# A change to a kernel

A Trainium2 kernel in Tile for eight cores. Each change is traced through the code before it is run; then its result is given, and at the end why.

## The inputs

From the reference program:

~~~python
D_MODEL = 1024
BATCH = 1
SEQ = 512
DEPTH = 2
N_A_LAYERS = DEPTH // 2
N_B_LAYERS = DEPTH - N_A_LAYERS
N_HEADS = 16
HEAD_DIM = 64
N_KV_GROUPS = 4
HEADS_PER_GROUP = N_HEADS // N_KV_GROUPS
D_FF = 4 * D_MODEL
CONV_WIDTH = 3
CMP_BLOCK = 32
CMP_STRIDE = 16
SEL_BLOCK = 64
SEL_TOP_N = 16
WINDOW = 512
PHI_HIDDEN = 256
N_BUCKETS = 32
MAX_DISTANCE = 128
Q_BLOCK = 128
EPS = 1e-6
NEG_INF = -1e30
FORCED_SCORE = 1e9
kernel_name = "yoco_shortconv_nsa_hybrid"
_drawn_inputs = setup_float32
def setup_float32(seed: int = 0) -> dict:
    key = jax.random.key(0)
    ks = jax.random.split(key, 22)
    f32 = jnp.float32
    D, H, G, dh = D_MODEL, N_HEADS, N_KV_GROUPS, HEAD_DIM
    def nrm(k, shape, scale):
        return jax.random.normal(k, shape, f32) * scale
    return {
        "x": nrm(ks[0], (BATCH, SEQ, D), 1.0),
        "rel_bias": nrm(ks[1], (N_BUCKETS, H), 0.5),
        "norm_mix": 1.0 + nrm(ks[2], (DEPTH, D), 0.1),
        "norm_mlp": 1.0 + nrm(ks[3], (DEPTH, D), 0.1),
        "mlp_w1": nrm(ks[4], (DEPTH, D, D_FF), D ** -0.5),
        "mlp_w2": nrm(ks[5], (DEPTH, D_FF, D), 0.5 * D_FF ** -0.5),
        "a_w_in": nrm(ks[6], (N_A_LAYERS, D, 3 * D), D ** -0.5),
        "a_conv_w": nrm(ks[7], (N_A_LAYERS, CONV_WIDTH, D), CONV_WIDTH ** -0.5),
        "a_w_out": nrm(ks[8], (N_A_LAYERS, D, D), D ** -0.5),
        "kv_norm": 1.0 + nrm(ks[9], (D,), 0.1),
        "w_kv": nrm(ks[10], (D, 6 * G * dh), D ** -0.5),
        "cmp_pe_k": nrm(ks[11], (CMP_BLOCK, dh), 0.1),
        "cmp_pe_v": nrm(ks[12], (CMP_BLOCK, dh), 0.1),
        "phi_k_w1": nrm(ks[13], (CMP_BLOCK * dh, PHI_HIDDEN), (CMP_BLOCK * dh) ** -0.5),
        "phi_k_w2": nrm(ks[14], (PHI_HIDDEN, dh), PHI_HIDDEN ** -0.5),
        "phi_v_w1": nrm(ks[15], (CMP_BLOCK * dh, PHI_HIDDEN), (CMP_BLOCK * dh) ** -0.5),
        "phi_v_w2": nrm(ks[16], (PHI_HIDDEN, dh), PHI_HIDDEN ** -0.5),
        "b_w_qg": nrm(ks[17], (N_B_LAYERS, D, H * dh + 3 * H), D ** -0.5),
        "b_w_o": nrm(ks[18], (N_B_LAYERS, H * dh, D), (H * dh) ** -0.5),
        "final_norm": 1.0 + nrm(ks[19], (D,), 0.1),
    }
def setup_float32(seed=0):
    import zlib
    import numpy as np
    out = dict(_drawn_inputs(seed))
    spreads = {}
    factors = {'kv_norm': 3.348, 'cmp_pe_k': 8.0, 'cmp_pe_v': 3.63}
    for name, (base, spread) in spreads.items():
        noise = np.random.default_rng([zlib.crc32(name.encode()), seed]).standard_normal(out[name].shape)
        drawn = base * np.exp(spread * noise) if base else spread * noise
        out[name] = __import__('jax').numpy.asarray(drawn.astype(out[name].dtype))
    for name, factor in factors.items():
        out[name] = (out[name] * factor).astype(out[name].dtype)
    return out
def setup_inputs():
    return {k: jnp.asarray(v).astype(jnp.bfloat16) for k, v in setup_float32(0).items()}
~~~

## The kernel

This version passes the check below.

~~~python
import math
from contextlib import ExitStack
import ml_dtypes
import numpy as np
import concourse.bass as bass
from concourse import mybir
BF = mybir.dt.bfloat16
F32 = mybir.dt.float32
AF = mybir.ActivationFunctionType
ALU = mybir.AluOpType
AX = mybir.AxisListType
E = mybir.EngineType
GROUPS = [list(range(8))]
ALL = ("core_a", "core_b", "hbm")
EPS = 1e-6
NEG = -1e30
ORDER = """
"""
def input_shard_spec():
    return {
        "rel_bias": (None, ALL),
        "mlp_w1": (None, None, ALL),
        "mlp_w2": (None, ALL, None),
        "a_conv_w": (None, None, ALL),
        "a_w_out": (None, ALL, None),
    }
def _bucket(d):
    f = np.float32
    logd = np.log(np.maximum(d, 1).astype(f) / f(16))
    large = 16 + (logd / f(math.log(128 / 16)) * f(16)).astype(np.int32)
    return np.where(d < 16, d, np.minimum(large, 31))
def _const_tables():
    bf = ml_dtypes.bfloat16
    i = np.arange(128)
    mats = np.zeros((128, 3, 128), np.float32)
    mats[i, 0, i] = 1
    mats[i, 1, 127 - i] = 1
    mats[i, 2, (i + 64) % 128] = 1
    onehot = np.zeros((32, 512), np.float32)
    d = 511 - np.arange(512)
    onehot[_bucket(d), np.arange(512)] = 1
    any_mask = (i >= 31).astype(np.float32).reshape(128, 1)
    return mats.astype(bf), onehot.astype(bf), any_mask
def kernel(tc, ins, outs):
    nc = tc.nc
    mats_np, onehot_np, any_np = _const_tables()
    mats_d = nc.inline_tensor(mats_np)
    onehot_d = nc.inline_tensor(onehot_np)
    any_d = nc.inline_tensor(any_np)
    scratch = nc.dram_tensor("bias_vec", [2, 1024], BF, kind="Internal")
    with (
        tc.sbuf_pool(name="w", bufs=1) as wp,
        tc.sbuf_pool(name="act", bufs=1) as ap,
        tc.sbuf_pool(name="tmp", bufs=1) as tp,
        tc.psum_pool(name="ps", bufs=1) as pp,
        ExitStack() as stack,
    ):
        gate_of = {}
        landing = {}
        for nm in ("rs0_0", "rs0_1", "m0_0", "m0_1", "m1_0", "m1_1", "fin_0", "fin_1"):
            landing[nm] = ap.tile([128, 8, 256], BF, name=nm + "_in")
        for nm in ("x1_0", "x1_1", "x2_0", "x2_1", "x3_0", "x3_1"):
            landing[nm] = ap.tile([128, 8, 8, 32], BF, name=nm + "_in")
        for nm in ("o_0", "o_1"):
            landing[nm] = ap.tile([128, 8, 32], BF, name=nm + "_in")
        cc = stack.enter_context(
            tc.collective(replica_groups=GROUPS, shared_outs=[t[:] for t in landing.values()], sems=len(landing))
        )
        sem_of = dict(zip(landing, cc.sems))
        def exchange(nm, in_, **pat):
            out = landing[nm]
            inc = cc.remote_dma_broadcast_einops(out[:], in_, remote_sem=sem_of[nm], **pat)
            trig = cc.last_trigger
            cc.wait_inc(sem_of[nm], inc, acquire=[out[:]])
            return out, trig
        nc.scalar.preload_act_table_set("natural_log_exp_and_others")
        pid_s = nc.sync.partition_id()
        pid_v = nc.vector.partition_id()
        mats = wp.tile([128, 3, 128], BF, name="mats")
        nc.scalar.dma_start(out=mats[:], in_=mats_d[:])
        src = [ap.tile([128, 8, 8, 32], BF, name=f"src{h}") for h in range(2)]
        x_tok2 = [t[:].rearrange("p a b c -> p (a b c)").rearrange("p (a b) -> p a b", a=2) for t in src]
        x_tok = [x_tok2[c // 2][:, c % 2, :] for c in range(4)]
        def load_x(c):
            nc.sync.dma_start(out=x_tok[c], in_=ins["x"][0, c * 128 : (c + 1) * 128, :])
        load_x(0)
        vrow = wp.tile([48, 128], BF, name="vrow")
        cwrow = wp.tile([3, 128], BF, name="cwrow")
        nc.scalar.dma_start(out=vrow[0:16, :], in_=ins["norm_mix"].rearrange("l (k p) -> (l k) p", p=128))
        nc.scalar.dma_start(out=cwrow[:], in_=ins["a_conv_w"][0])
        load_x(1)
        early = wp.tile([128, 8192], BF, name="early")
        w_in = early[:, 0:3072].rearrange("p (k c f) -> p k c f", k=8, c=3)
        w_out = early[:, 3072:4096]
        xT = [early[:, 4096 + 2048 * h : 6144 + 2048 * h].rearrange("p (k t) -> p k t", k=8) for h in range(2)]
        phi1 = early[:].rearrange("p (j f) -> p j f", j=32)
        w_in_flat = early[:, 0:3072].rearrange("p (k f) -> p k f", k=8)
        w_in_src = ins["a_w_in"][0].rearrange("(k p) f -> p k f", p=128)
        for part in (2, 1, 0):
            nc.sync.dma_start(out=w_in[:, :, part, :], in_=w_in_src[:, :, bass.ds(pid_s * 128 + part * 1024, 128)])
        nc.sync.dma_start(out=w_out, in_=ins["a_w_out"][0])
        load_x(2)
        load_x(3)
        nc.sync.dma_start(out=vrow[16:32, :], in_=ins["norm_mlp"].rearrange("l (k p) -> (l k) p", p=128))
        nc.sync.dma_start(out=vrow[32:40, :], in_=ins["kv_norm"].rearrange("(k p) -> k p", p=128))
        nc.sync.dma_start(out=vrow[40:48, :], in_=ins["final_norm"].rearrange("(k p) -> k p", p=128))
        rb = wp.tile([32, 2], BF, name="rb")
        nc.sync.dma_start(out=rb[:], in_=ins["rel_bias"][:, :])
        onehot = wp.tile([32, 512], BF, name="onehot")
        nc.sync.dma_start(out=onehot[:], in_=onehot_d[:])
        w12 = [wp.tile([128, 8192], BF, name=f"w12_{l}") for l in range(2)]
        w1 = [t[:, 0:4096].rearrange("p (k f) -> p k f", k=8) for t in w12]
        w2 = [t[:, 4096:8192].rearrange("p (k f) -> p k f", k=4) for t in w12]
        w_o = w12[0][:].rearrange("p (k f) -> p k f", k=8)
        wq = wp.tile([128, 8, 128], BF, name="wq")
        wkv = wp.tile([128, 8, 390], BF, name="wkv")
        wk, wr, wv = wkv[:, :, 0:128], wkv[:, :, 128:256], wkv[:, :, 256:390]
        phi2k = wp.tile([128, 2, 2, 64], BF, name="phi2k")
        phi2v = wp.tile([128, 2, 64], BF, name="phi2v")
        w1_src = [ins["mlp_w1"][l].rearrange("(k p) f -> p k f", p=128) for l in range(2)]
        w2_src = [ins["mlp_w2"][l].rearrange("(k p) f -> p k f", p=128) for l in range(2)]
        wo_src = ins["b_w_o"][0].rearrange("(k p) f -> p k f", p=128)
        kv_src = ins["w_kv"].rearrange("(k p) f -> p k f", p=128)
        qg_src = ins["b_w_qg"][0].rearrange("(k p) f -> p k f", p=128)
        phi_src = [ins[nm].rearrange("(j d) h -> d j h", d=64) for nm in ("phi_k_w1", "phi_v_w1")]
        grp = (pid_s // 2) * 64
        def behind(d, gate):
            tc.add_manual_dep(
                d.ins, gate.ins.name,
                mybir.DependencyInfo(mybir.DependencyClass.Sync, mybir.DependencyReason.DATA),
                reason="bulk transfer behind an exchange",
            )
        def load(out, in_, gate=None):
            d = nc.sync.dma_start(out=out, in_=in_)
            if gate is not None:
                behind(d, gate)
        def load_w1(l, qs, gate=None):
            for q in qs:
                load(w1[l][:, 2 * q : 2 * q + 2, :], w1_src[l][:, 2 * q : 2 * q + 2, :], gate)
        def load_w2(l, qs, gate=None):
            for q in qs:
                load(w2[l][:, q, :], w2_src[l][:, q, :], gate)
        def load_q(gate):
            load(wq[:], qg_src[:, :, bass.ds(pid_s * 128, 128)], gate)
        def load_kv(parts, gate):
            for lo, part in parts:
                load(wkv[:, :, lo : lo + 64], kv_src[:, :, bass.ds(grp + part * 256, 64)], gate)
        def load_gates(gate):
            load(wkv[:, :, 384:390], qg_src[:, :, bass.ds(pid_s * 6 + 1024, 6)], gate)
        def load_phi(i, gate):
            for q in range(4):
                load(phi1[64 * i : 64 * i + 64, 8 * q : 8 * q + 8, :], phi_src[i][:, 8 * q : 8 * q + 8, :], gate)
        def load_phi2(gate):
            for dup in range(2):
                load(phi2k[:, :, dup, :], ins["phi_k_w2"].rearrange("(m p) d -> p m d", p=128), gate)
            load(phi2v[:], ins["phi_v_w2"].rearrange("(m p) d -> p m d", p=128), gate)
        def load_wo(qs, gate):
            for q in qs:
                load(w_o[:, q, :], wo_src[:, q, :], gate)
        load_w1(0, (0, 1))
        anym = wp.tile([128, 1], F32, name="anym")
        nc.sync.dma_start(out=anym[:], in_=any_d[:])
        perow = wp.tile([32, 128], BF, name="perow")
        nc.sync.dma_start(out=perow[:, 0:64], in_=ins["cmp_pe_k"][:, :])
        nc.sync.dma_start(out=perow[:, 64:128], in_=ins["cmp_pe_v"][:, :])
        load_w1(0, (2,))
        eps = wp.tile([128, 1], F32, name="eps")
        nc.vector.memset(eps[:], EPS)
        ones_f = wp.tile([128, 128], F32, name="ones_f")
        nc.vector.memset(ones_f[:], 1.0)
        ones_b = wp.tile([128, 128], BF, name="ones_b")
        nc.vector.memset(ones_b[:], 1.0)
        vpad = ap.tile([128, 514], BF, name="vpad")
        nc.vector.memset(vpad[:, 0:2], 0.0)
        uvec = wp.tile([2, 1024], BF, name="uvec")
        nc.vector.memset(uvec[:, 512:1024], NEG)
        warm = wp.tile([128, 512], BF, name="warm")
        nc.gpsimd.memset(warm[:], 0.0)
        ident, anti, swap = mats[:, 0, :], mats[:, 1, :], mats[:, 2, :]
        ident_f = wp.tile([128, 128], F32, name="ident_f")
        vcol = wp.tile([128, 48], F32, name="vcol")
        vcolb = wp.tile([128, 48], BF, name="vcolb")
        cwc = wp.tile([128, 3], F32, name="cwc")
        gq = wp.tile([128, 8], BF, name="gq")
        g_mix = [vcol[:, 8 * l : 8 * l + 8] for l in range(2)]
        g_mlp = [vcol[:, 16 + 8 * l : 24 + 8 * l] for l in range(2)]
        g_kv, g_fin = vcol[:, 32:40], vcol[:, 40:48]
        gb_mix = [vcolb[:, 8 * l : 8 * l + 8] for l in range(2)]
        dconv = wp.tile([128, 3, 128], BF, name="dconv")
        dfin = wp.tile([128, 8, 128], BF, name="dfin")
        Wt = wp.tile([128, 2, 512], BF, name="Wt")
        Cb = wp.tile([128, 2, 4, 31], F32, name="Cb")
        peT = wp.tile([128, 32], F32, name="peT")
        hank = wp.tile([128, 2, 896], BF, name="hank")
        ss = ap.tile([128, 4], F32, name="ss")
        rcol = ap.tile([128, 4], F32, name="rcol")
        R = ap.tile([128, 512], F32, name="R")
        R2 = ap.tile([128, 512], F32, name="R2")
        gT = [ap.tile([128, 256], BF, name=f"gT{h}") for h in range(2)]
        xown = [ap.tile([128, 8, 32], BF, name=f"xown{h}") for h in range(2)]
        hidden = [ap.tile([128, 4, 256], BF, name=f"hidden{h}") for h in range(2)]
        qT = ap.tile([128, 512], BF, name="qT")
        qS = ap.tile([128, 512], BF, name="qS")
        kT = ap.tile([128, 512], BF, name="kT")
        blk = ap.tile([128, 32, 31], BF, name="blk")
        vt = ap.tile([128, 4, 128], BF, name="vt")
        gate = ap.tile([128, 4, 3, 2], F32, name="gate")
        rs_all = ap.tile([128, 4, 3, 2], F32, name="rs_all")
        hid = ap.tile([128, 4, 31], BF, name="hid")
        kc = ap.tile([128, 31], BF, name="kc")
        oT = [ap.tile([128, 256], BF, name=f"oT{h}") for h in range(2)]
        xb_t = {(l, h): ap.tile([128, 8, 32], BF, name=f"xb{l}_{h}") for l in (1, 3) for h in range(2)}
        xf_t = {(l, h): ap.tile([128, 8, 32], F32, name=f"xf{l}_{h}") for l in (1, 2, 3) for h in range(2)}
        rsq_t = {(l, h): ap.tile([128, 32], F32, name=f"rsq{l}_{h}") for l in (1, 3) for h in range(2)}
        ops, D = {}, {}
        def view(t):
            return t[:].rearrange("p k t -> p (k t)")
        def bcast_m(r):
            return r[:].unsqueeze(1).to_broadcast([128, 8, 32])
        tmp_shapes = {
            "junk": ([128, 1024], BF, 2),
            "lncol": ([128, 1], F32, 2),
            "dgr": ([128, 128], F32, 2),
            "u1": ([128, 256], BF, 2),
            "cr": ([128, 256], BF, 2),
            "sq": ([128, 8, 32], BF, 2),
            "lnb": ([128, 32], F32, 2),
            "rl": ([128, 256], BF, 3),
            "scl": ([128, 8, 32], F32, 2),
            "rr": ([128, 32], F32, 2),
            "xn": ([128, 8, 32], BF, 2),
            "gn": ([128, 2, 6], F32, 2),
            "ge": ([128, 2, 6], F32, 2),
            "sb": ([128, 512], F32, 3),
            "nm": ([128, 1], F32, 4),
            "p": ([128, 512], BF, 4),
            "pt": ([128, 512], BF, 4),
            "hn": ([128, 32], F32, 2),
            "he": ([128, 32], F32, 2),
            "st": ([128, 4, 31], F32, 1),
            "mxc": ([128, 4], F32, 1),
            "pc": ([128, 4, 31], BF, 1),
            "cf": ([128, 6], F32, 2),
            "ob": ([128, 3, 2, 64], BF, 2),
            "lnf": ([128, 1], F32, 2),
            "rf": ([128, 1], F32, 2),
        }
        free = {nm: [tp.tile(s, d, name=f"{nm}{i}") for i in range(n)] for nm, (s, d, n) in tmp_shapes.items()}
        mm_banks = [pp.tile([128, 512], F32, name=f"mm{i}") for i in range(3)]
        free["mm"] = [b[:, o : o + 256] for o in (0, 256) for b in mm_banks]
        free["sp"] = [pp.tile([128, 512], F32, name=f"sp{i}") for i in range(2)]
        free["oo"] = [pp.tile([128, 512], F32, name=f"oo{i}") for i in range(2)]
        tp_bank = pp.tile([128, 1024], BF, name="tpb")
        free["tp"] = [tp_bank[:, o : o + 512] for o in (0, 512)]
        def get(nm):
            assert free[nm], f"no free {nm}"
            return free[nm].pop(0)
        def put(nm, t):
            free[nm].append(t)
        def t_warm(n):
            wps = get("sp")
            for _ in range(n):
                nc.tensor.matmul(wps[:], warm[:, 0:128], warm[:], start=True, stop=True)
            put("sp", wps)
            yield
        def t_ident():
            nc.vector.tensor_copy(ident_f[:], ident)
            yield
        def t_gains():
            vps = get("tp")
            nc.tensor.transpose(vps[:, 0:16], vrow[0:16, :], ident[0:16, 0:16])
            yield
            nc.vector.tensor_copy(vcol[:, 0:16], vps[:, 0:16])
            put("tp", vps)
            yield
        def t_gains_late():
            vps = get("tp")
            nc.tensor.transpose(vps[:, 0:48], vrow[:], ident[0:48, 0:48])
            yield
            nc.vector.tensor_copy(vcol[:, 16:48], vps[:, 16:48])
            yield
            nc.vector.tensor_copy(vcolb[:], vps[:, 0:48])
            put("tp", vps)
            yield
        def t_conv_weights():
            cps = get("tp")
            nc.tensor.transpose(cps[:, 0:3], cwrow[:], ident[0:3, 0:3])
            yield
            nc.vector.tensor_copy(cwc[:], cps[:, 0:3])
            put("tp", cps)
            yield
            for j in range(3):
                nc.gpsimd.tensor_scalar(out=dconv[:, j, :], in0=ident, scalar1=cwc[:, j : j + 1], scalar2=None, op0=ALU.mult)
            yield
        def t_fold(w, gcol, lo, hi, ks=range(8)):
            for k in ks:
                nc.vector.tensor_scalar(out=w[:, k, lo:hi], in0=w[:, k, lo:hi], scalar1=gcol[:, k : k + 1], scalar2=None, op0=ALU.mult)
                yield
        def t_fold_act(w, gcol, lo, hi, ks):
            for k in ks:
                nc.scalar.activation(w[:, k, lo:hi], w[:, k, lo:hi], AF.Copy, scale=gcol[:, k : k + 1])
                yield
        def t_fold_q():
            nc.vector.tensor_scalar(out=gq[:], in0=gb_mix[1], scalar1=0.125, scalar2=None, op0=ALU.mult)
            yield
            for lo in (0, 64):
                nc.vector.tensor_tensor(
                    out=wq[:, :, lo : lo + 64], in0=wq[:, :, lo : lo + 64], in1=gq[:].unsqueeze(2).to_broadcast([128, 8, 64]), op=ALU.mult
                )
                yield
            nc.vector.tensor_tensor(
                out=wkv[:, :, 384:390], in0=wkv[:, :, 384:390], in1=gb_mix[1].unsqueeze(2).to_broadcast([128, 8, 6]), op=ALU.mult
            )
            yield
        def t_transpose(c):
            for kh in range(2):
                ps = get("tp")
                for k in range(4):
                    kk = 4 * kh + k
                    nc.tensor.transpose(ps[:, k * 128 : (k + 1) * 128], x_tok[c][:, kk * 128 : (kk + 1) * 128], ident)
                yield
                nc.vector.tensor_copy(
                    xT[c // 2][:, 4 * kh : 4 * kh + 4, (c % 2) * 128 : (c % 2) * 128 + 128], ps[:].rearrange("p (k t) -> p k t", k=4)
                )
                put("tp", ps)
                yield
        def t_stats(c):
            junk = get("junk")
            nc.scalar.activation(junk[:], x_tok[c], AF.Square, accum_out=ss[:, c : c + 1])
            put("junk", junk)
            yield
            ln = get("lncol")
            nc.scalar.activation(ln[:], ss[:, c : c + 1], AF.Ln, scale=1.0 / 1024, bias=eps[:])
            yield
            nc.scalar.activation(rcol[:, c : c + 1], ln[:], AF.Exp, scale=-0.5)
            put("lncol", ln)
            yield
        def t_bcast(h):
            rp = get("mm")
            for c in (2 * h, 2 * h + 1):
                dg = get("dgr")
                nc.vector.tensor_scalar(out=dg[:], in0=ident_f[:], scalar1=rcol[:, c : c + 1], scalar2=None, op0=ALU.mult)
                yield
                nc.tensor.matmul(rp[:, (c % 2) * 128 : (c % 2) * 128 + 128], ones_f[:], dg[:], start=True, stop=True)
                put("dgr", dg)
                yield
            cols = slice(h * 256, h * 256 + 256)
            nc.scalar.activation(R2[:, cols], rp[:], AF.Square)
            yield
            nc.scalar.activation(R[:, cols], rp[:], AF.Copy)
            put("mm", rp)
            yield
        def t_in(h, part):
            ps = get("mm")
            for k in range(8):
                nc.tensor.matmul(ps[:], w_in[:, k, part, :], xT[h][:, k, :], start=k == 0, stop=k == 7)
            D["in", h, part] = ps
            yield
        def t_conv(h):
            cols = slice(h * 256, (h + 1) * 256)
            u1 = get("u1")
            nc.vector.tensor_tensor(out=u1[:], in0=D["in", h, 2][:], in1=R2[:, cols], op=ALU.mult)
            put("mm", D["in", h, 2])
            yield
            nc.vector.tensor_tensor(out=vpad[:, 2 + h * 256 : 258 + h * 256], in0=D["in", h, 1][:], in1=u1[:], op=ALU.mult)
            put("mm", D["in", h, 1])
            put("u1", u1)
            yield
            cv = get("mm")
            for j in range(3):
                nc.tensor.matmul(cv[:], dconv[:, j, :], vpad[:, h * 256 + j : h * 256 + j + 256], start=j == 0, stop=j == 2)
            yield
            cr = get("cr")
            nc.vector.tensor_tensor(out=cr[:], in0=cv[:], in1=R[:, cols], op=ALU.mult)
            put("mm", cv)
            yield
            nc.vector.tensor_tensor(out=gT[h][:], in0=D["in", h, 0][:], in1=cr[:], op=ALU.mult)
            put("mm", D["in", h, 0])
            put("cr", cr)
            yield
        def evict_partial(h, ps, m):
            out = src[h][:, :, m, :]
            in_ = ps[:].rearrange("p (s t) -> p s t", s=8)
            if m % 2:
                nc.scalar.activation(out, in_, AF.Copy)
            else:
                nc.vector.tensor_copy(out, in_)
        def scatter(h, name):
            return exchange(name, src[h][:].rearrange("p s m t -> p s (m t)"), rearrange="R p S f -> S p R f")[1]
        def t_out0(h):
            for m in range(8):
                ps = get("mm")
                nc.tensor.matmul(ps[:], w_out[:, m * 128 : (m + 1) * 128], gT[h][:], start=True, stop=True)
                yield
                evict_partial(h, ps, m)
                put("mm", ps)
                yield
            gate_of["rs0", h] = scatter(h, f"rs0_{h}")
            yield
        def t_xown():
            for h in range(2):
                nc.vector.tensor_copy(xown[h][:], xT[h][:, :, bass.ds(pid_v * 32, 32)])
                yield
        def reduce(name):
            ps = get("mm")
            for r in range(8):
                nc.tensor.matmul(ps[:], ident, landing[name][:, r, :], start=r == 0, stop=r == 7)
            return ps
        def send_raw(l, h, ps, resid):
            xb, xf = xb_t[l, h], xf_t[l, h]
            nc.vector.tensor_tensor(out=view(xb), in0=ps[:], in1=resid, op=ALU.add)
            yield
            gate_of[l, h] = exchange(f"x{l}_{h}", xb[:], repeat="R p k t -> S p k R t")[1]
            yield
            nc.vector.tensor_tensor(out=view(xf), in0=ps[:], in1=resid, op=ALU.add)
            put("mm", ps)
            yield
        def t_x1(h):
            ps = reduce(f"rs0_{h}")
            yield
            yield from send_raw(1, h, ps, view(xown[h]))
        def sumsq_ln(xt, dt=F32):
            sq = get("sq")
            nc.scalar.activation(view(sq), view(xt), AF.Square)
            yield
            ps = get("mm")
            for k in range(8):
                nc.tensor.matmul(ps[:, 0:32], ones_b[:], sq[:, k, :], start=k == 0, stop=k == 7)
            put("sq", sq)
            yield
            ln = get("lnb")
            nc.scalar.activation(ln[:], ps[:, 0:32], AF.Ln, scale=1.0 / 1024, bias=eps[:])
            put("mm", ps)
            yield
            return ln
        def t_rsq(l, h):
            ln = yield from sumsq_ln(xf_t[l, h])
            nc.scalar.activation(rsq_t[l, h][:], ln[:], AF.Exp, scale=-1.0)
            put("lnb", ln)
            yield
        def t_up(l, h):
            xall = landing[f"x{2 * l + 1}_{h}"]
            for m in range(4):
                ps = get("mm")
                for k in range(8):
                    nc.tensor.matmul(ps[:], w1[l][:, k, m * 128 : (m + 1) * 128], xall[:, k, :, :], start=k == 0, stop=k == 7)
                yield
                rl = get("rl")
                nc.scalar.activation(rl[:], ps[:], AF.Relu)
                put("mm", ps)
                yield
                nc.vector.tensor_tensor(out=hidden[h][:, m, :], in0=rl[:], in1=rl[:], op=ALU.mult)
                put("rl", rl)
                yield
        def t_down(l, h):
            for m in range(8):
                ps = get("mm")
                for k in range(4):
                    nc.tensor.matmul(ps[:], w2[l][:, k, m * 128 : (m + 1) * 128], hidden[h][:, k, :], start=k == 0, stop=k == 3)
                yield
                evict_partial(h, ps, m)
                put("mm", ps)
                yield
            gate_of["m", l, h] = scatter(h, f"m{l}_{h}")
            yield
        def add_scaled(ps, l, h, y):
            t = get("scl")
            nc.vector.tensor_tensor(out=t[:], in0=ps[:].rearrange("p (k t) -> p k t", k=8), in1=bcast_m(rsq_t[l, h]), op=ALU.mult)
            put("mm", ps)
            yield
            nc.vector.tensor_tensor(out=view(y), in0=view(t), in1=view(xf_t[l, h]), op=ALU.add)
            put("scl", t)
            yield
        def t_bias_vector():
            ups = get("sp")
            nc.tensor.matmul(ups[0:2, :], rb[:], onehot[:], start=True, stop=True)
            yield
            nc.scalar.activation(uvec[:, 0:512], ups[0:2, :], AF.Copy)
            put("sp", ups)
            yield
            nc.sync.dma_start(out=scratch[:, :], in_=uvec[:])
            sa = scratch.ap()
            nc.sync.dma_start(out=hank[:], in_=bass.AP(sa.tensor, 0, [[1, 128], [1024, 2], [1, 896]]))
            yield
        def t_bias_tables():
            for hh in range(2):
                wps2 = get("sp")
                nc.tensor.matmul(wps2[:], anti, hank[:, hh, 0:512], start=True, stop=True)
                yield
                nc.scalar.activation(Wt[:, hh, :], wps2[:], AF.Copy)
                put("sp", wps2)
                yield
            cps = get("mm")
            for hh in range(2):
                for qt in range(4):
                    o = (hh * 4 + qt) * 31
                    c0 = 415 - 128 * qt
                    nc.tensor.matmul(cps[:, o : o + 31], anti, hank[:, hh, c0 : c0 + 481 : 16], start=True, stop=True)
            yield
            nc.scalar.activation(Cb[:].rearrange("p a b c -> p (a b c)"), cps[:, 0:248], AF.Copy)
            put("mm", cps)
            yield
        def t_pe():
            peps = get("tp")
            nc.tensor.transpose(peps[:, 0:32], perow[:], ident[0:32, 0:32])
            yield
            nc.scalar.activation(peT[:], peps[:, 0:32], AF.Copy)
            put("tp", peps)
            yield
        def t_x2(h):
            ps = reduce(f"m0_{h}")
            yield
            x2f = xf_t[2, h]
            yield from add_scaled(ps, 1, h, x2f)
            ln = yield from sumsq_ln(x2f)
            rr = get("rr")
            nc.scalar.activation(rr[:], ln[:], AF.Exp, scale=-0.5)
            put("lnb", ln)
            yield
            xn = get("xn")
            nc.vector.tensor_tensor(out=xn[:], in0=x2f[:], in1=bcast_m(rr), op=ALU.mult)
            put("rr", rr)
            yield
            gate_of[2, h] = exchange(f"x2_{h}", xn[:], repeat="R p k t -> S p k R t")[1]
            put("xn", xn)
            yield
        def proj(h, w):
            ps = get("mm")
            for k in range(8):
                nc.tensor.matmul(ps[:], w[:, k, :], landing[f"x2_{h}"][:, k, :, :], start=k == 0, stop=k == 7)
            return ps
        def t_q(h):
            cols = slice(h * 256, (h + 1) * 256)
            ps = proj(h, wq)
            yield
            nc.scalar.activation(qT[:, cols], ps[:], AF.Copy)
            put("mm", ps)
            yield
            ps = get("mm")
            nc.tensor.matmul(ps[:], swap, qT[:, cols], start=True, stop=True)
            yield
            nc.scalar.activation(qS[:, cols], ps[:], AF.Copy)
            put("mm", ps)
            yield
        def t_k(h):
            cols = slice(h * 256, (h + 1) * 256)
            ps = proj(h, wk)
            yield
            nc.vector.tensor_copy(kT[:, cols], ps[:])
            put("mm", ps)
            yield
        def t_v(h):
            ps = get("sp")
            for c in range(2):
                for k in range(8):
                    nc.tensor.matmul(ps[:, c * 134 : c * 134 + 134], landing[f"x2_{h}"][:, k, 4 * c : 4 * c + 4, :], wv[:, k, :], start=k == 0, stop=k == 7)
            yield
            pv = ps[:, 0:268].rearrange("p (c f) -> p c f", c=2)
            nc.scalar.activation(vt[:, 2 * h : 2 * h + 2, :], pv[:, :, 0:128], AF.Copy)
            yield
            gn = get("gn")
            nc.vector.tensor_scalar(out=gn[:], in0=pv[:, :, 128:134], scalar1=-1.0, scalar2=60.0, op0=ALU.mult, op1=ALU.min)
            put("sp", ps)
            yield
            ge = get("ge")
            nc.scalar.activation(ge[:], gn[:], AF.Exp)
            put("gn", gn)
            yield
            nc.vector.tensor_scalar(out=ge[:], in0=ge[:], scalar1=1.0, scalar2=None, op0=ALU.add)
            yield
            nc.vector.reciprocal(
                gate[:, 2 * h : 2 * h + 2, :, :].rearrange("p c b h -> p c h b"), ge[:].rearrange("p c (h b) -> p c h b", h=2)
            )
            put("ge", ge)
            yield
            if h == 0:
                nc.vector.tensor_scalar(out=gate[:, 0, 0, :], in0=gate[:, 0, 0, :], scalar1=anym[:], scalar2=None, op0=ALU.mult)
                yield
        def t_r(h):
            ps = proj(h, wr)
            yield
            raw = ps[:].rearrange("p (n j) -> p n j", j=16)
            n1 = 16 if h == 0 else 15
            n2 = 15 if h == 0 else 16
            b0 = 16 * h
            pe1 = peT[:, 0:16].unsqueeze(1).to_broadcast([128, n1, 16])
            pe2 = peT[:, 16:32].unsqueeze(1).to_broadcast([128, n2, 16])
            nc.vector.tensor_tensor(out=blk[:, 0:16, b0 : b0 + n1].rearrange("p j n -> p n j"), in0=raw[:, 0:n1, :], in1=pe1, op=ALU.add)
            yield
            s2 = 1 if h == 0 else 0
            d2 = 0 if h == 0 else 15
            nc.vector.tensor_tensor(out=blk[:, 16:32, d2 : d2 + n2].rearrange("p j n -> p n j"), in0=raw[:, s2 : s2 + n2, :], in1=pe2, op=ALU.add)
            put("mm", ps)
            yield
        def t_att(qt, hh, br):
            n = qt + 1
            w = 128 * n
            half = slice(0, 64) if br == 0 else slice(64, 128)
            qsrc = qT if (hh == 0) == (br == 0) else qS
            sp = get("sp")
            nc.tensor.matmul(sp[:, 0:w], qsrc[half, qt * 128 : (qt + 1) * 128], kT[half, 0:w], start=True, stop=True)
            yield
            sb = get("sb")
            nm = get("nm")
            nc.vector.tensor_tensor_reduce(
                out=sb[:, 0:w], in0=sp[:, 0:w], in1=Wt[:, hh, 384 - 128 * qt : 512], scale=-1.0, scalar=3e38,
                op0=ALU.add, op1=ALU.min, accum_out=nm[:],
            )
            put("sp", sp)
            yield
            p = get("p")
            nc.scalar.activation(p[:, 0:w], sb[:, 0:w], AF.Exp, scale=-1.0, bias=nm[:], accum_out=rs_all[:, qt, 1 + br, hh : hh + 1])
            put("sb", sb)
            put("nm", nm)
            yield
            tps = get("tp")
            for kt in range(n):
                nc.tensor.transpose(tps[:, kt * 128 : (kt + 1) * 128], p[:, kt * 128 : (kt + 1) * 128], ident)
            put("p", p)
            yield
            pt = get("pt")
            if (qt + hh + br) % 3 == 0:
                nc.scalar.activation(pt[:, 0:w], tps[:, 0:w], AF.Copy)
            else:
                nc.vector.tensor_copy(pt[:, 0:w], tps[:, 0:w])
            put("tp", tps)
            yield
            if qt not in ops:
                ops[qt] = get("oo")
            o = ((1 + br) * 2 + hh) * 64
            for kt in range(n):
                nc.tensor.matmul(
                    ops[qt][:, o : o + 64], pt[:, kt * 128 : (kt + 1) * 128], vt[:, kt, br * 64 : br * 64 + 64], start=kt == 0, stop=kt == n - 1
                )
            put("pt", pt)
            yield
        def t_cmp_hidden(h, i):
            lo, hi = (0, 15) if h == 0 else (15, 31)
            n = hi - lo
            hp = get("sp")
            rows = slice(64 * i, 64 * i + 64)
            for m in range(2):
                o = m * n
                for j in range(32):
                    nc.tensor.matmul(hp[:, o : o + n], phi1[rows, j, m * 128 : (m + 1) * 128], blk[rows, j, lo:hi], start=j == 0, stop=j == 31)
                yield
            hn = get("hn")
            nc.vector.tensor_scalar(out=hn[:, 0 : 2 * n], in0=hp[:, 0 : 2 * n], scalar1=-1.0, scalar2=60.0, op0=ALU.mult, op1=ALU.min)
            yield
            he = get("he")
            nc.scalar.activation(he[:, 0 : 2 * n], hn[:, 0 : 2 * n], AF.Exp)
            put("hn", hn)
            yield
            nc.vector.tensor_scalar(out=he[:, 0 : 2 * n], in0=he[:, 0 : 2 * n], scalar1=1.0, scalar2=None, op0=ALU.add)
            yield
            nc.vector.reciprocal(he[:, 0 : 2 * n], he[:, 0 : 2 * n])
            yield
            nc.vector.tensor_tensor(
                out=hid[:, 2 * i : 2 * i + 2, lo:hi], in0=hp[:, 0 : 2 * n].rearrange("p (a b) -> p a b", a=2),
                in1=he[:, 0 : 2 * n].rearrange("p (a b) -> p a b", a=2), op=ALU.mult,
            )
            put("he", he)
            put("sp", hp)
            yield
        def t_cmp_k(h):
            n = 15 if h == 0 else 31
            kp = get("mm")
            for m in range(2):
                nc.tensor.matmul(kp[:, 0:n], phi2k[:, m, :, :], hid[:, m, 0:n], start=m == 0, stop=m == 1)
            yield
            nc.scalar.activation(kc[:, 0:n], kp[:, 0:n], AF.Copy)
            put("mm", kp)
            yield
            st = get("st")
            for hh in range(2):
                sc = get("sp")
                rows = slice(64 * hh, 64 * hh + 64)
                for qi in range(2):
                    qt = 2 * h + qi
                    nc.tensor.matmul(sc[:, qi * n : qi * n + n], qT[rows, qt * 128 : (qt + 1) * 128], kc[rows, 0:n], start=True, stop=True)
                yield
                nc.vector.tensor_tensor(
                    out=st[:, 2 * hh : 2 * hh + 2, 0:n], in0=sc[:, 0 : 2 * n].rearrange("p (a b) -> p a b", a=2),
                    in1=Cb[:, hh, 2 * h : 2 * h + 2, 0:n], op=ALU.add,
                )
                put("sp", sc)
                yield
            mxc = get("mxc")
            nc.vector.tensor_reduce(out=mxc[:], in_=st[:, :, 0:n], op=ALU.max, axis=AX.X)
            yield
            nc.vector.tensor_tensor(out=st[:, :, 0:n], in0=st[:, :, 0:n], in1=mxc[:].unsqueeze(2).to_broadcast([128, 4, n]), op=ALU.subtract)
            put("mxc", mxc)
            yield
            pc = get("pc")
            nc.scalar.activation(pc[:, :, 0:n], st[:, :, 0:n], AF.Exp)
            put("st", st)
            yield
            nc.vector.tensor_reduce(
                out=rs_all[:, 2 * h : 2 * h + 2, 0, :].rearrange("p q h -> p h q"), in_=pc[:, :, 0:n].rearrange("p (h q) n -> p h q n", h=2),
                op=ALU.add, axis=AX.X,
            )
            yield
            ctp = get("tp")
            for i in range(4):
                nc.tensor.transpose(ctp[0:n, i * 128 : (i + 1) * 128], pc[:, i, 0:n], ident)
            put("pc", pc)
            yield
            ct = ap.tile([n, 512], BF, name=f"ct{h}")
            nc.scalar.activation(ct[:], ctp[0:n, 0:512], AF.Copy)
            put("tp", ctp)
            D["ct", h] = ct
            yield
        def t_cmp_v(h):
            n = 15 if h == 0 else 31
            kp = get("mm")
            for m in range(2):
                nc.tensor.matmul(kp[0:n, 0:64], hid[:, 2 + m, 0:n], phi2v[:, m, :], start=m == 0, stop=m == 1)
            yield
            vc = ap.tile([n, 64], BF, name=f"vc{h}")
            nc.scalar.activation(vc[:], kp[0:n, 0:64], AF.Copy)
            put("mm", kp)
            D["vc", h] = vc
            yield
        def t_fin_q(qt):
            h = qt // 2
            op = ops[qt]
            for hh in range(2):
                i = hh * 2 + qt % 2
                nc.tensor.matmul(op[:, hh * 64 : hh * 64 + 64], D["ct", h][:, i * 128 : (i + 1) * 128], D["vc", h][:], start=True, stop=True)
            yield
            cf = get("cf")
            nc.vector.reciprocal(cf[:], rs_all[:, qt, :, :].rearrange("p a b -> p (a b)"))
            yield
            nc.vector.tensor_tensor(out=cf[:], in0=cf[:], in1=gate[:, qt, :, :].rearrange("p a b -> p (a b)"), op=ALU.mult)
            yield
            ob = get("ob")
            nc.vector.tensor_tensor(
                out=ob[:].rearrange("p a b c -> p (a b) c"), in0=op[:, 0:384].rearrange("p (a c) -> p a c", c=64),
                in1=cf[:].unsqueeze(2).to_broadcast([128, 6, 64]), op=ALU.mult,
            )
            put("cf", cf)
            put("oo", op)
            yield
            tps = get("mm")
            for br in range(3):
                nc.tensor.matmul(tps[:, 0:128], ob[:, br, :, :], ident, start=br == 0, stop=br == 2)
            put("ob", ob)
            yield
            nc.scalar.activation(oT[h][:, (qt % 2) * 128 : (qt % 2) * 128 + 128], tps[:, 0:128], AF.Copy)
            put("mm", tps)
            yield
        def t_send_o(h):
            gate_of["o", h] = exchange(f"o_{h}", oT[h][:].rearrange("p (s t) -> p s t", s=8), rearrange="R p S t -> S p R t")[1]
            yield
        def t_x3(h):
            ps = get("mm")
            for m in range(8):
                for k in range(8):
                    nc.tensor.matmul(ps[:, m * 32 : (m + 1) * 32], w_o[:, k, m * 128 : (m + 1) * 128], landing[f"o_{h}"][:, k, :], start=k == 0, stop=k == 7)
                if m % 4 == 3:
                    yield
            yield from send_raw(3, h, ps, view(xf_t[2, h]))
        def t_dfin():
            for k in range(8):
                nc.vector.tensor_scalar(out=dfin[:, k, :], in0=ident, scalar1=g_fin[:, k : k + 1], scalar2=None, op0=ALU.mult)
                yield
        def t_final(h):
            ps = reduce(f"m1_{h}")
            yield
            x4 = ap.tile([128, 8, 32], BF, name=f"x4_{h}")
            yield from add_scaled(ps, 3, h, x4)
            sq = get("sq")
            nc.scalar.activation(view(sq), view(x4), AF.Square)
            yield
            fp = get("sp")
            for q in range(4):
                rows = slice(32 * q, 32 * q + 32)
                for k in range(2):
                    kk = 2 * q + k
                    nc.tensor.matmul(fp[rows, k * 128 : (k + 1) * 128], x4[:, kk, :], dfin[:, kk, :], start=True, stop=True)
            yield
            sp = get("sp")
            for q in range(4):
                for k in range(8):
                    nc.tensor.matmul(sp[32 * q : 32 * q + 32, 0:1], sq[:, k, :], ones_b[:, 0:1], start=k == 0, stop=k == 7)
            put("sq", sq)
            yield
            ln = get("lnf")
            nc.scalar.activation(ln[:], sp[:, 0:1], AF.Ln, scale=1.0 / 1024, bias=eps[:])
            put("sp", sp)
            yield
            rf = get("rf")
            nc.scalar.activation(rf[:], ln[:], AF.Exp, scale=-0.5)
            put("lnf", ln)
            yield
            ob = ap.tile([128, 256], BF, name=f"fin{h}")
            nc.vector.tensor_scalar(out=ob[:], in0=fp[:, 0:256], scalar1=rf[:], scalar2=None, op0=ALU.mult)
            put("sp", fp)
            put("rf", rf)
            yield
            exchange(f"fin_{h}", ob[:], repeat="R p f -> S p R f")
            yield
        def t_store(h, gate=None):
            dst = outs[0][0, h * 256 : (h + 1) * 256, :].rearrange("(r t) (q f) -> q t r f", t=32, q=4)
            for q in range(4):
                d = (nc.sync if q % 2 else nc.scalar).dma_start(out=dst[q], in_=landing[f"fin_{h}"][32 * q : 32 * q + 32, :, :])
                if gate is not None:
                    behind(d, gate_of[gate])
            yield
        def t_load(fn):
            fn()
            yield
        T = {}
        T["warm"] = lambda: t_warm(4)
        T["T0"] = lambda: t_transpose(0)
        T["ID"] = t_ident
        T["T1"] = lambda: t_transpose(1)
        T["G"] = t_gains
        T["S0"] = lambda: t_stats(0)
        T["S1"] = lambda: t_stats(1)
        T["CW"] = t_conv_weights
        T["FU"] = lambda: t_fold(w_in_flat, g_mix[0], 256, 384)
        T["B0"] = lambda: t_bcast(0)
        T["I0u"] = lambda: t_in(0, 2)
        T["FC"] = lambda: t_fold(w_in_flat, g_mix[0], 128, 256, range(5))
        T["FCa"] = lambda: t_fold_act(w_in_flat, g_mix[0], 128, 256, (5, 6, 7))
        T["I0c"] = lambda: t_in(0, 1)
        T["FB"] = lambda: t_fold(w_in_flat, g_mix[0], 0, 128, range(5))
        T["FBa"] = lambda: t_fold_act(w_in_flat, g_mix[0], 0, 128, (5, 6, 7))
        T["I0b"] = lambda: t_in(0, 0)
        T["C0"] = lambda: t_conv(0)
        T["O0"] = lambda: t_out0(0)
        T["Lrs0_0"] = lambda: t_load(lambda: (load_w1(0, (3,), gate_of["rs0", 0]), load_w2(0, (0, 1, 2), gate_of["rs0", 0])))
        T["T2"] = lambda: t_transpose(2)
        T["S2"] = lambda: t_stats(2)
        T["T3"] = lambda: t_transpose(3)
        T["S3"] = lambda: t_stats(3)
        T["I1u"] = lambda: t_in(1, 2)
        T["B1"] = lambda: t_bcast(1)
        T["I1c"] = lambda: t_in(1, 1)
        T["I1b"] = lambda: t_in(1, 0)
        T["XO"] = t_xown
        T["C1"] = lambda: t_conv(1)
        T["X1_0"] = lambda: t_x1(0)
        T["O1"] = lambda: t_out0(1)
        T["Lrs0_1"] = lambda: t_load(lambda: (load_w2(0, (3,), gate_of["rs0", 1]), load_q(gate_of["rs0", 1]), load_kv(((0, 2), (64, 4)), gate_of["rs0", 1])))
        T["GL"] = t_gains_late
        T["BV"] = t_bias_vector
        T["F10"] = lambda: t_fold(w1[0], g_mlp[0], 0, 512)
        T["RS1_0"] = lambda: t_rsq(1, 0)
        T["U0_0"] = lambda: t_up(0, 0)
        T["X1_1"] = lambda: t_x1(1)
        T["Lx1_1"] = lambda: t_load(lambda: (load_kv(((128, 0), (192, 1), (256, 3), (320, 5)), gate_of[1, 1]), load_gates(gate_of[1, 1]), load_phi(0, gate_of[1, 1])))
        T["D0_0"] = lambda: t_down(0, 0)
        T["Lm0_0"] = lambda: t_load(lambda: (load_phi(1, gate_of["m", 0, 0]), load_phi2(gate_of["m", 0, 0])))
        T["RS1_1"] = lambda: t_rsq(1, 1)
        T["U0_1"] = lambda: t_up(0, 1)
        T["PE"] = t_pe
        T["BT"] = t_bias_tables
        T["X2_0"] = lambda: t_x2(0)
        T["Lx2_0"] = lambda: t_load(lambda: load_w1(1, range(3), gate_of[2, 0]))
        T["FQ"] = t_fold_q
        T["D0_1"] = lambda: t_down(0, 1)
        T["Lm0_1"] = lambda: t_load(lambda: (load_w1(1, (3,), gate_of["m", 0, 1]), load_wo((0, 1, 2), gate_of["m", 0, 1])))
        T["FKV"] = lambda: t_fold(wkv, g_kv, 0, 384)
        T["Q0"] = lambda: t_q(0)
        T["K0"] = lambda: t_k(0)
        T["R0"] = lambda: t_r(0)
        T["X2_1"] = lambda: t_x2(1)
        T["Lx2_1"] = lambda: t_load(lambda: load_wo((3, 4, 5, 6, 7), gate_of[2, 1]))
        T["V0"] = lambda: t_v(0)
        T["H00"] = lambda: t_cmp_hidden(0, 0)
        T["H01"] = lambda: t_cmp_hidden(0, 1)
        for hh in range(2):
            for br in range(2):
                T[f"A0{hh}{br}"] = lambda hh=hh, br=br: t_att(0, hh, br)
        T["CK0"] = lambda: t_cmp_k(0)
        T["CV0"] = lambda: t_cmp_v(0)
        for hh in range(2):
            for br in range(2):
                T[f"A1{hh}{br}"] = lambda hh=hh, br=br: t_att(1, hh, br)
        T["N0"] = lambda: t_fin_q(0)
        T["N1"] = lambda: t_fin_q(1)
        T["SO0"] = lambda: t_send_o(0)
        T["Lo0"] = lambda: t_load(lambda: load_w2(1, range(4), gate_of["o", 0]))
        T["Q1"] = lambda: t_q(1)
        T["K1"] = lambda: t_k(1)
        T["R1"] = lambda: t_r(1)
        T["V1"] = lambda: t_v(1)
        T["X3_0"] = lambda: t_x3(0)
        T["H10"] = lambda: t_cmp_hidden(1, 0)
        T["H11"] = lambda: t_cmp_hidden(1, 1)
        for hh in range(2):
            for br in range(2):
                T[f"A2{hh}{br}"] = lambda hh=hh, br=br: t_att(2, hh, br)
        T["CK1"] = lambda: t_cmp_k(1)
        T["CV1"] = lambda: t_cmp_v(1)
        T["N2"] = lambda: t_fin_q(2)
        T["F11"] = lambda: t_fold(w1[1], g_mlp[1], 0, 512)
        for hh in range(2):
            for br in range(2):
                T[f"A3{hh}{br}"] = lambda hh=hh, br=br: t_att(3, hh, br)
        T["N3"] = lambda: t_fin_q(3)
        T["SO1"] = lambda: t_send_o(1)
        T["RS3_0"] = lambda: t_rsq(3, 0)
        T["U1_0"] = lambda: t_up(1, 0)
        T["X3_1"] = lambda: t_x3(1)
        T["D1_0"] = lambda: t_down(1, 0)
        T["DF"] = t_dfin
        T["RS3_1"] = lambda: t_rsq(3, 1)
        T["U1_1"] = lambda: t_up(1, 1)
        T["E0"] = lambda: t_final(0)
        T["D1_1"] = lambda: t_down(1, 1)
        T["Z0"] = lambda: t_store(0, ("m", 1, 1))
        T["E1"] = lambda: t_final(1)
        T["Z1"] = lambda: t_store(1)
        with tc.manual_schedule(engines={E.PE, E.DVE, E.Activation, E.Pool}):
            live = {}
            order = [(name, n) for name, n in (one.split("*") if "*" in one else (one, "1") for one in ORDER.split())]
            for name, n in order or [(name, "0") for name in T]:
                if name not in live:
                    live[name] = T[name]()
                count = int(n)
                if count == 0:
                    for _ in live[name]:
                        pass
                for _ in range(count):
                    next(live[name])
            for name in T:
                for _ in live[name]:
                    raise AssertionError(f"task {name} is not done")
~~~

## The check

Each version is built for the chip and then run in the instruction-level simulator with its race detector on. The run must end, and the outputs must be finite and agree with the reference within bounds. A version can fail by a data race, a semaphore race, a deadlock, NaN or inf, wrong values, a read of memory that it has not written, or a refusal by the build. The simulator fills memory that was never written with NaN and refuses most reads of bytes that still belong to an earlier tile. Tile gives a tile its slot at its first write; tiles of one tag take their slots in the order in which the code first writes them, while other ready work may be reordered; a deadlock over slots is found when the kernel is built.

## Change 1, to the kernel above

~~~diff
--- before.py
+++ after.py
@@ -15,6 +15,19 @@
 EPS = 1e-6
 NEG = -1e30
 ORDER = """
+XO*2 warm S0 T0 ID T0*2 T1 T0 S0*2 T1*2 S1 T1 CW*3 S1*2 B0*6 S2 T2*3 G T2 G S2 BV FU S2 T3 FU*2 FBa GL FU*2 FBa FU*2 FBa FU FB S3 I0u FB*4 S3 T3 I0b
+S3 B1 FCa FC FCa FC*2 FCa FC*2 B1*2 I0c C0 BV*2 GL F10*2 B1 F10 C0 B1 T3 C0 B1 T3 I1c F10 C0*2 O0 F10 O0*4 PE O0*11 BT O0 Lrs0_0 PE F10 I1u BT DF*3 BT
+DF C1 BT*2 C1 I1b BT DF*2 C1 DF*2 GL C1 X1_0 C1 O1 FQ X1_0*3 O1*8 RS1_0 O1*4 RS1_0 O1*4 Lrs0_1 RS1_0*2 F10*2 U0_0 X1_1 U0_0*2 X1_1 U0_0 X1_1 Lx1_1
+X1_1 RS1_1 U0_0 RS1_1 U0_0*2 RS1_1*2 U0_0*4 FQ U0_1 FQ U0_0 D0_0 U0_1 D0_0*4 U0_1 D0_0*11 U0_1 D0_0 Lm0_0 U0_1*6 FKV*3 U0_1 FKV*2 X2_0 FKV*3 U0_1 X2_0
+D0_1 X2_0*2 D0_1*2 X2_0 D0_1 FQ X2_0 D0_1 X2_0*3 Lx2_0 D0_1*11 V0 D0_1 Lm0_1 V0*2 R0 V0*4 K0 R0*2 K0 Q0*2 H00 F11*2 A000 F11 X2_1 A000*2 F11*2 A000
+A111 F11 X2_1 A000 Q0 A111 Q0 H00 X2_1 A110 A111 X2_1 A110 A000 A111 X2_1 A110 H00 A101 X2_1 A110 A101 X2_1*2 A101 A001 X2_1 Lx2_1 A110 A111 A110 A101
+A001 A111 A001 A101 A010 A101 A010 H00 A001 A011 A010 H00 A001*2 A011*2 A010 H00 A010 H01 H00 F11 CK0 R1 F11 CK0*3 A011 R1 A010 H01 R1 CK0*2 K1 CK0*3
+A011*2 V1 H01 CK0 H01*4 CK0 K1 CV0 V1*2 CK0 A100*2 H11 CV0 N0*3 V1*2 A100 N0 H11 N0 V1 N0 A100 H11 A100 H11 Q1 H11*2 A100 N1*4 Q1 H10 N1 H11 A311 N1
+A311 CV1*2 Q1 H10 SO0 Lo0 Q1 A310 A311 X3_0 H10 A310 H10 A310 A201 H10 X3_0 H10 A201 A310 A201 H10 A210 X3_0 A310 A301 A201 X3_0 A310 A210 A201 A301
+CK1 A311 A201 A210 X3_0 A200 A210 A301 A311 A200 A300 A210 A301 CK1 A311 A200 A300 A210 A301 CK1*3 A200 RS3_0 A301 CK1*2 A300 A200 RS3_0 A211 CK1 U1_0
+RS3_0 CK1 A211 CK1 RS3_0 A211 U1_0 CK1*2 A200 U1_0*3 A300*2 A211 U1_0*2 A211 U1_0 A300 N3*4 A211 N2*3 U1_0*2 N2 U1_0 N3 N2 U1_0 N3 N2 D1_0 SO1 D1_0*2
+X3_1 D1_0 X3_1*2 D1_0 X3_1*2 D1_0*2 RS3_1 D1_0*6 U1_1 D1_0 U1_1 D1_0 U1_1*2 D1_0*2 U1_1 RS3_1 U1_1*2 RS3_1*2 U1_1*4 E0 U1_1 D1_1 E0 D1_1*4 E0*2
+D1_1*11 E0 D1_1 E0*5 Z0 E1*10 Z1
 """
 def input_shard_spec():
     return {
~~~

### Trace

1. The diff has one hunk, in the string `ORDER`. It changes from empty to a list of task names with step counts. Empty, `order or [(name, "0") for name in T]` ran each task to its end in the order of the `T[...]` lines. Now each generator is advanced `count` steps at the listed place. No instruction, shape, semaphore or pool size changes. What moves is the trace order, with the `free` lists, `D`, `ops` and `gate_of`.

2. What does trace order mean here? Tile derives RAW, WAR and WAW from the order in which instructions are traced. The body runs under `tc.manual_schedule(engines={E.PE, E.DVE, E.Activation, E.Pool})`. A read traced after its producer gets a wait. A read traced before its producer gets none, and the later write becomes a WAR successor. Each moved read therefore needs its writer earlier in the list, or in the code ahead of it.

3. First entries: `XO*2 warm S0 T0 ID T0*2 T1 T0`. `t_xown` has two steps, so both run before any other task. Step h is `nc.vector.tensor_copy(xown[h][:], xT[h][:, :, bass.ds(pid_v * 32, 32)])`. Who has written `xT[h]` by then?

4. `xT` is a view: `early[:, 4096 + 2048 * h : 6144 + 2048 * h]`. In bf16 bytes per partition, `xT[0]` is 8192 to 12287 and `xT[1]` is 12288 to 16383. Writers of `early` traced before the task loop are the three `w_in` DMAs (columns 0 to 3071) and the `w_out` DMA (columns 3072 to 4095). They end at byte 8191. No memset covers `early`. The slot exists because those DMAs write it, but bytes 8192 to 16383 have no writer yet.

5. The only writer of `xT` is `t_transpose`: `nc.vector.tensor_copy(xT[c // 2][:, 4 * kh : 4 * kh + 4, ...], ...)`, at steps 2 and 4 of T0 to T3. T0's step 2 comes after `ID`, well after `XO*2`. T2 and T3, which fill `xT[1]`, finish later still: T3's fourth step is in the second line of the list. `load_phi` also writes `early`, but only in `Lx1_1` and `Lm0_0`.

6. Could the copy be put behind the transposes anyway? Under step 2 it cannot: the transposes' evictions are later writers on the same DVE stream and would be ordered after the read. Their source also depends on PE output that is traced later. In the old order `T["XO"]` followed T0 to T3, so RAW waits covered the read.

7. Trips: on core 0, XO step 0 reads columns 4096 + 256k + 0..31 for k = 0..7; core 3 reads offset 96..127; core 7 offset 224..255. Every element lies in the unwritten range on every core. XO step 1 is the same with 2048 more columns. All 256 elements per partition of both copies are unwritten memory.

8. Would anything overwrite `xown` later? No: `t_xown` is its only writer, and `XO` is listed once with its whole count. `t_x1` passes `view(xown[h])` as `resid` to `send_raw`, which adds it to the reduced sum and broadcasts. NaN would therefore also travel into x1 and onwards, but the read happens first.

9. Does the Python trace fail earlier on step counts, which would make it a build failure? T0 1+2+1 = 4; S0 1+2 = 3; CW 3 of 3; B0 6 of 6; FU 1+2+2+2+1 = 8; FB 1+4 = 5; FBa 3; GL 3; BV 1+2 = 3; C0 1+1+1+2 = 5; O0 1+4+11+1 = 17; FQ 4 of 4; D0_1 1+2+1+1+11+1 = 17; X2_0 9 of 9; FKV 3+2+3 = 8; A100 2+1+1+1+1 = 6. These all match their yields. The rest are not counted here.

10. Free lists: "tp" has two halves. T0's third step and T1's first hold both, and T0's fourth puts one back. T2's third plus G's first hold two, then T2's last and G's second release them. `GL` keeps one from line 1 to line 3; T3's two uses and PE's one each take the other and return it before the next. "oo" has two entries: A0 takes one and A1 one. N0's and N1's fourth steps return them before A310 and A201 reach their sixth steps. No empty list is met among these.

11. Other moved reads. `I0u` follows all eight FU steps and T0 and T1. `I0b` follows FB's fifth and FBa's third. FCa and FC end before `I0c`. C0 follows B0's R2 and R. B1's second column is traced after S3's third step. F10 and DF follow GL's second step, which writes `vcol[:, 16:48]`, and FQ's first step follows GL's third, which writes `vcolb`. FQ's second step follows `Lrs0_1`, which loads `wq`. These close.

12. Later reuse: `Lm0_1`, which loads `w_o` over `w12[0]`, follows D0_1's seventeenth step, so its overwrite is a WAR that Tile orders. A110 uses `qS` and starts after Q0's fourth step. A000 and A111 use `qT`, written at Q0's second. N1 follows A100's sixth step. No second fault appears.

13. Ranking. Reading bytes 8192 to 16383 of `early` before any write is certain on all cores and schedules, among the first DVE instructions after the memsets. The NaN in `xown` and in x1 is its consequence, so the unwritten read comes first. No earlier builder refusal was found in the counts and pools examined. The forecast is a read of memory that was never written.

Verdict before the run: it reads memory that it has not written, or goes out of bounds (chance of passing: 3 in 100).

### Result

The version read memory that it had not written, or went out of bounds.

~~~text
concourse.bass_interp.WorkerFailure: Worker process crashed during simulation: 1 (exit code 1), 2 (exit code 1), 4 (exit code 1), 5 (exit code 1), 7 (exit code 1), 8 (exit code 1)
Worker 1 raised RuntimeError: Attempt to read data for sbuf tensor early_143 (id: 27) accessed memory that's uninitialized
(The other workers' errors are in this exception's `raised`, and on stderr.)
~~~

## Trying a fix

Steps 3 to 7 found it: the message's tensor `early` is what `XO*2` reads through `xT`, ahead of every transpose. The repair must trace `XO` after T3's fourth step, but before `X1_0` reads `xown` and `Lx1_1` overwrites `early`; just before `X1_0` meets all three.

~~~diff
--- before.py
+++ after.py
@@ -16,7 +16,7 @@
 NEG = -1e30
 ORDER = """
-XO*2 warm S0 T0 ID T0*2 T1 T0 S0*2 T1*2 S1 T1 CW*3 S1*2 B0*6 S2 T2*3 G T2 G S2 BV FU S2 T3 FU*2 FBa GL FU*2 FBa FU*2 FBa FU FB S3 I0u FB*4 S3 T3 I0b
+warm S0 T0 ID T0*2 T1 T0 S0*2 T1*2 S1 T1 CW*3 S1*2 B0*6 S2 T2*3 G T2 G S2 BV FU S2 T3 FU*2 FBa GL FU*2 FBa FU*2 FBa FU FB S3 I0u FB*4 S3 T3 I0b
 S3 B1 FCa FC FCa FC*2 FCa FC*2 B1*2 I0c C0 BV*2 GL F10*2 B1 F10 C0 B1 T3 C0 B1 T3 I1c F10 C0*2 O0 F10 O0*4 PE O0*11 BT O0 Lrs0_0 PE F10 I1u BT DF*3 BT
-DF C1 BT*2 C1 I1b BT DF*2 C1 DF*2 GL C1 X1_0 C1 O1 FQ X1_0*3 O1*8 RS1_0 O1*4 RS1_0 O1*4 Lrs0_1 RS1_0*2 F10*2 U0_0 X1_1 U0_0*2 X1_1 U0_0 X1_1 Lx1_1
+DF C1 BT*2 C1 I1b BT DF*2 C1 DF*2 GL C1 XO*2 X1_0 C1 O1 FQ X1_0*3 O1*8 RS1_0 O1*4 RS1_0 O1*4 Lrs0_1 RS1_0*2 F10*2 U0_0 X1_1 U0_0*2 X1_1 U0_0 X1_1 Lx1_1
 X1_1 RS1_1 U0_0 RS1_1 U0_0*2 RS1_1*2 U0_0*4 FQ U0_1 FQ U0_0 D0_0 U0_1 D0_0*4 U0_1 D0_0*11 U0_1 D0_0 Lm0_0 U0_1*6 FKV*3 U0_1 FKV*2 X2_0 FKV*3 U0_1 X2_0
 D0_1 X2_0*2 D0_1*2 X2_0 D0_1 FQ X2_0 D0_1 X2_0*3 Lx2_0 D0_1*11 V0 D0_1 Lm0_1 V0*2 R0 V0*4 K0 R0*2 K0 Q0*2 H00 F11*2 A000 F11 X2_1 A000*2 F11*2 A000
~~~

All four transpose tasks have ended in the second list line, so both copies gain waits on written columns of `early`. The count stays 2 and no free list is touched. `load_phi` then becomes a later writer that waits for the copies. The remaining risk is a second misplaced entry in the attention or final part, which the early crash would have hidden; the counts and producers recounted there show none. Chance of passing: 90 in 100.

The patched version passed the check.

The run confirms that with `XO*2` ahead of `X1_0` no unwritten byte is read, and that no later fault was hidden; the patched version was not run on a chip. The patch cures the fault and gives up only the copies' place at the head of `ORDER`. Directly after T3's fourth step would do too. "recounted there" goes too far: the attention and final parts are not fully counted in print.

## Why change 1 failed

Tile draws dependencies in the order of tracing, so a read traced before its writer gets no wait on it, and the later write is held behind the read instead. With an empty `ORDER`, the order of the `T[...]` lines protected the copies: `T["XO"]` stands after `T0` to `T3`.

A chip would be harmed too (not run): `xown` would take whatever bytes lay in SBUF, and `send_raw` adds it as the residual of x1, so the output would be wrong.

The trace in hindsight. The forecast was right. Step 5 decided it, with step 4's byte map. Step 9 left some step counts open ("The rest are not counted here"); the first run already settles that doubt, since a wrong count would have stopped the tracing at `next(live[name])` or at the "is not done" assertion, and simulation began. Step 12's "No second fault appears" could not be judged from that run, which stopped at the early read. The patched version moves nothing but `XO*2` and passes, so it holds for the rest of the list.

To carry over. When a change reorders the tracing of tasks under Tile, find for each moved read the steps that write the value it needs, through every view of the shared tile, and check that they are traced earlier and that any step which reuses those bytes, as `load_phi` does here, is traced later; a read traced first gets no wait on a later writer.
